# A change to a kernel

A Trainium2 kernel in raw Bass. Each change is traced through the code before it is run; then its result is given, and at the end why.

## The inputs

From the reference program:

~~~python
D_MODEL = 1024
BATCH = 1
SEQ = 1024
DEPTH = 1
DEC_BATCH = 8
DEC_SEQ = 8
PAST_LEN = 1024
PAGE_SIZE = 128
D_MIX = D_MODEL
HEAD_DIM = 64
H_GLA = (3 * D_MIX) // (8 * HEAD_DIM)
GLA_DK = HEAD_DIM // 2
GLA_DV = HEAD_DIM
GLA_LR = 16
GLA_GATE_NORM = 16.0
GLA_CHUNK = 64
GLA_W = H_GLA * GLA_DV
POOL_WIDTH = D_MIX // 4
POOL_WINDOWS = (2, 4, 8, 16)
POOL_GROUP = POOL_WIDTH // 4
POOL_HIST = 16 - 1
H_FOX = (3 * D_MIX) // (8 * HEAD_DIM)
FOX_W = H_FOX * HEAD_DIM
Q_BLOCK = 128
N_META = 16
EPS = 1e-6
SPLIT_SIZES = (H_GLA * GLA_DK, H_GLA * GLA_DK, GLA_W, GLA_LR, GLA_W,
               POOL_WIDTH, POOL_WIDTH,
               FOX_W, FOX_W, FOX_W, H_FOX, FOX_W)
D_IN = sum(SPLIT_SIZES)
SPLIT_IDX = tuple(sum(SPLIT_SIZES[:i + 1]) for i in range(len(SPLIT_SIZES) - 1))
kernel_name = "hymba_gla_pool_fox_step"
_drawn_inputs = setup_inputs
def setup_inputs(seed: int = 0) -> dict:
    key = jax.random.key(seed)
    ks = jax.random.split(key, 24)
    n_pages = PAST_LEN // PAGE_SIZE
    n_used = DEC_BATCH * n_pages
    n_phys = (n_used * 5) // 4
    nrm = jax.random.normal
    page_table = jax.random.permutation(ks[0], n_phys)[:n_used].reshape(DEC_BATCH, n_pages).astype(jnp.int32)
    fox_bias_base = jnp.linspace(1.0, 4.0, H_FOX)[None, :]
    return {
        "x_prompt": nrm(ks[1], (BATCH, SEQ, D_MODEL), jnp.float32),
        "x_sample": nrm(ks[2], (DEC_BATCH, DEC_SEQ, D_MODEL), jnp.float32),
        "cache_fox_k": nrm(ks[3], (DEPTH, n_phys, PAGE_SIZE, H_FOX, HEAD_DIM), jnp.float32),
        "cache_fox_v": nrm(ks[4], (DEPTH, n_phys, PAGE_SIZE, H_FOX, HEAD_DIM), jnp.float32),
        "cache_fox_logf": jax.nn.log_sigmoid(2.0 + 0.5 * nrm(ks[5], (DEPTH, n_phys, PAGE_SIZE, H_FOX), jnp.float32)),
        "state_gla": 0.5 * nrm(ks[6], (DEPTH, DEC_BATCH, H_GLA, GLA_DK, GLA_DV), jnp.float32),
        "state_pool": nrm(ks[7], (DEPTH, DEC_BATCH, POOL_HIST, POOL_WIDTH), jnp.float32),
        "page_table": page_table,
        "meta_tokens": nrm(ks[8], (N_META, D_MODEL), jnp.float32),
        "norm_pre": 1.0 + 0.05 * nrm(ks[9], (DEPTH, D_MODEL), jnp.float32),
        "norm_post": 1.0 + 0.05 * nrm(ks[10], (DEPTH, D_MODEL), jnp.float32),
        "w_in": nrm(ks[11], (DEPTH, D_MODEL, D_IN), jnp.float32) * D_MODEL ** -0.5,
        "gla_w_up": nrm(ks[12], (DEPTH, GLA_LR, H_GLA * GLA_DK), jnp.float32) * GLA_LR ** -0.5,
        "gla_b_gate": 0.1 * nrm(ks[13], (DEPTH, H_GLA * GLA_DK), jnp.float32),
        "gla_norm": 1.0 + 0.05 * nrm(ks[14], (DEPTH, GLA_DV), jnp.float32),
        "pool_w": nrm(ks[15], (DEPTH, 4, POOL_GROUP, POOL_GROUP), jnp.float32) * POOL_GROUP ** -0.5,
        "pool_scale": 1.0 + 0.1 * nrm(ks[16], (DEPTH, POOL_WIDTH), jnp.float32),
        "fox_b_f": fox_bias_base + 0.3 * nrm(ks[17], (DEPTH, H_FOX), jnp.float32),
        "w_out": nrm(ks[18], (DEPTH, D_MIX, D_MODEL), jnp.float32) * D_MIX ** -0.5,
    }
def setup_inputs(seed=0):
    import zlib
    import numpy as np
    out = dict(_drawn_inputs(seed))
    spreads = {}
    factors = {'cache_fox_logf': 3.956}
    for name, (base, spread) in spreads.items():
        noise = np.random.default_rng([zlib.crc32(name.encode()), seed]).standard_normal(out[name].shape)
        drawn = base * np.exp(spread * noise) if base else spread * noise
        out[name] = __import__('jax').numpy.asarray(drawn.astype(out[name].dtype))
    for name, factor in factors.items():
        out[name] = (out[name] * factor).astype(out[name].dtype)
    return out
~~~

## The kernel

This version passes the check below. Parts that the changes do not touch are left out, as marked.

~~~python
from contextlib import ExitStack
import concourse.bass as bass
from concourse import mybir
F32 = mybir.dt.float32
F32R = mybir.dt.float32r
BF16 = mybir.dt.bfloat16
I32 = mybir.dt.int32
ALU = mybir.AluOpType
ACT = mybir.ActivationFunctionType
AX = mybir.AxisListType
P = 128
D = 1024
KT = D // P
SEQ, NMETA = 1024, 16
NB, TS = 8, 8
LP = NMETA + SEQ
NS = NB * TS
# ... lines 18 to 20 left out
H, HD = 6, 64
DK, DV = 32, 64
LR = 16
PAGE, NPAGE = 128, 8
PAST = PAGE * NPAGE
HIST = 15
CH = 64
NCH = SEQ // CH
EPS = 1e-6
GATE = 1.0 / 16.0
NEG = -1e30
# ... lines 32 to 34 left out
CHUNKS = [[(W_LR, 0, LR), (W_FF, 32, H)]]
# ... lines 36 to 44 left out
C_LF, C_GV, C_PV, C_GKA, C_GQA, C_QKB = 0, 1, 4, 6, 7, 8
C_FK, C_FQ, C_GG, C_PG, C_FG, C_FV = 9, 12, 15, 18, 20, 23
NCHUNK = len(CHUNKS)
GATES = list(range(C_GG, C_FG + 3))
GBLOCKS = [(NMETA + P * j, P) for j in range(NTILE)] + [(LP, NS), (0, NMETA)]
# ... lines 50 to 56 stand in the diff
    s[6] = [("pool", 1, i) for i in range(3)]
# ... lines 58 to 67 left out
    s[13] = [("meansq", i, q) for i in range(3) for q in range(3)]
# ... lines 69 to 83 stand in the diff
    order, given = [], 0
    def post(j, p):
        out = []
        for h in (2 * p, 2 * p + 1):
            out += [("R", ("probsT", j, h, i)) for i in range((j + 4) // 3)]
        return out + [("R", ("attend", j, p))]
# ... lines 90 to 120 left out
def build(nc, a, o):
    with ExitStack() as ctx:
        def sb(name, shape, dt=F32):
            return ctx.enter_context(nc.sbuf_tensor(name, shape, dt))
        def sem(name):
            return ctx.enter_context(nc.semaphore(name))
# ... lines 127 to 130 left out
        VR = sb("VR", [P, 10, 384])
        ident = sb("ident", [P, P])
        identb = sb("identb", [P, P], BF16)
        causal = sb("causal", [P, CH])
        causal_s = sb("causal_s", [NS, NS])
        same_seq = sb("same_seq", [NS, NB])
        page_before = sb("page_before", [NS, NS])
        pick_row = sb("pick_row", [P, H, P], BF16)
        mask_neg = sb("mask_neg", [P, P], BF16)
        pick_q = sb("pick_q", [TS, 96], BF16)
        mask_new = sb("mask_new", [TS, TS], BF16)
        block_mean = sb("block_mean", [P, P])
        pool_w = sb("pool_w", [P, 2, P])
        negF = sb("negF", [P, LP], BF16)
        small = sb("small", [P, 44])
        gpre = small[:, 0:8]
        bgate = small[:, 8:10]
        gnorm = small[:, 10:11]
        pscale = small[:, 11:13]
        eps = small[:, 13:14]
        one = small[:, 14:15]
        ssq = small[:, 15:24]
# ... lines 153 to 155 left out
        zstat = small[:, 38:40]
        head_of = small[:, 40:44]
        bfox = sb("bfox", [H, 1])
        w_up = sb("w_up", [LR, H * DK])
# ... lines 160 to 212 left out
        xg = RA[:, 0:3 * D].rearrange("p (a k t) -> p a k t", a=3, k=KT)
        squares = RA[:, 3 * D:4 * D]
        rstd, refine = RA[:, 4 * D:4 * D + 9], RA[:, 4 * D + 9:4 * D + 18]
        at = 2 * NPAGE * 384
        sprobT = [sprobT0[:, :, :], RA[:, at:at + 9 * H * TS].rearrange("p (g q) -> p g q", q=H * TS)]
        v_new = q_odd[0:TS, :].rearrange("p (a n) -> p a n", a=2)
# ... lines 219 to 225 stand in the diff
        d_out = sem("d_out")
        d_pool_out, d_state_out, d_k_out = sem("d_pool_out"), sem("d_state_out"), sem("d_k_out")
        d_k, d_v = [sem("d_k0"), sem("d_k1")], [sem("d_v0"), sem("d_v1")]
        d_bias = [sem("d_bias0"), sem("d_bias1")]
        d_wo = [sem("d_wo0"), sem("d_wo1")]
        d_post, d_xres, d_y = sem("d_post"), sem("d_xres"), sem("d_y")
        consts_set, pool_step = sem("consts_set"), sem("pool_step")
        wz = sem("wz")
        sq_done, rms_done, xs_done = sem("sq_done"), sem("rms_done"), sem("xs_done")
        xt_full, xg_done, xhi_done, xlo_done = sem("xt_full"), sem("xg_done"), sem("xhi_done"), sem("xlo_done")
        xlo_dve = sem("xlo_dve")
        whi_done, wlo_done = sem("whi_done"), sem("wlo_done")
        in_full = sem("in_full")
        in_free = [sem("in_free0"), sem("in_free1")]
        ring_full = sem("ring_full")
        ring_free = [sem("ring_free0"), sem("ring_free1")]
        s_full = sem("s_full")
        s_free = [sem("s_free0"), sem("s_free1")]
        act_step, dve_step = sem("act_step"), sem("dve_step")
        abs_done, ln_done, b_done, e_done, kd_sub, kd_exp = (
            sem("abs_done"), sem("ln_done"), sem("b_done"), sem("e_done"), sem("kd_sub"), sem("kd_exp"))
        zf_done, negF_done, page_scanned, fnew_done = sem("zf_done"), sem("negF_done"), sem("page_scanned"), sem("fnew_done")
        kb_moved = sem("kb_moved")
        qheads_done = sem("qheads_done")
        pool_done, kdseq_done, s0_scaled = sem("pool_done"), sem("kdseq_done"), sem("s0_scaled")
        osq_done, orstd_done, o_normed = sem("osq_done"), sem("orstd_done"), sem("o_normed")
        gexp_done, gated = sem("gexp_done"), sem("gated")
        sbias_zero, fprob_done, srows_zero = sem("sbias_zero"), sem("fprob_done"), sem("srows_zero")
# ... lines 254 to 258 left out
        zstat_done, z_done, y_done = sem("zstat_done"), sem("z_done"), sem("y_done")
# ... lines 260 to 286 left out
        def s_ready(eng, user):
            eng.wait_ge(s_full, SF[user] + 1)
# ... lines 289 to 298 left out
        def probsT_drain(eng, key, copy):
# ... lines 300 to 309 left out
        def x_low(eng, i):
            eng.wait_ge(xhi_done, i + 1)
            for r0, r1, col in xcols(XORDER[i]):
                ins = eng.tensor_tensor(xl[:, :, col:col + r1 - r0], xg[:, i % 3, :, r0:r1],
# ... lines 314 to 319 stand in the diff
        W_COUNT = []
        for c in range(NCHUNK):
            W_COUNT.append((W_COUNT[c - 2] if c >= 2 else 0) + 16 * len(CHUNKS[c]))
        @block.sync
        def _(sp):
# ... lines 325 to 330 left out
            def load_w(c):
# ... lines 332 to 336 left out
                for col, at_, n in CHUNKS[c]:
# ... lines 338 to 345 stand in the diff
                    sp.wait_ge(xs_done, 9)
                    sp.wait_ge(xt_full, 9)
                    sp.dma_start(hist_rows, a["state_pool"][0].rearrange("b t c -> (b t) c")).then_inc(d_hist, 16)
                if c == 3:
# ... lines 350 to 356 left out
                    for b in range(NB):
                        sp.dma_start(nf_d[b, :, 0:PAST].rearrange("h (g k) -> g h k", k=PAGE),
                                     page_F[NPAGE * b:NPAGE * b + NPAGE]).then_inc(d_nf, 16)
# ... lines 360 to 462 left out
        def _(pool):
            g = pool
            n = [0]
            def link(ins):
                n[0] += 1
                ins.then_inc(pool_step, 1)
# ... lines 469 to 519 stand in the diff
                if c >= 2:
# ... lines 521 to 528 stand in the diff
            link(g.memset(reset, 1.0))
            link(g.memset(reset[:, 0:1], 0.0))
            link(g.memset(reset[:, NMETA:LP].rearrange("p (c t) -> p c t", t=CH)[:, :, 0:1], 0.0))
            link(g.memset(reset[:, LP:NT].rearrange("p (c t) -> p c t", t=TS)[:, :, 0:1], 0.0))
            g.memset(ones_row, 1.0).then_inc(consts_set, 1)
            w_low(1)
            g.wait_ge(d_idx, 16)
# ... lines 536 to 542 stand in the diff
# ... lines 543 to 545 left out
            for b in range(NB):
# ... lines 547 to 551 left out
                elif b >= 2:
                    drained(g, ("s_attend", b - 2))
# ... lines 554 to 570 left out
        def _(act):
            n = [0]
            def link(ins):
# ... lines 574 to 595 stand in the diff
# ... lines 596 to 600 left out
            def w_high(c):
                if c >= NCHUNK:
# ... lines 603 to 617 left out
            def drain(key):
# ... lines 619 to 624 stand in the diff
                                   bias=bgate[0:r, g:g + 1]).then_inc(freed(key), 1)
# ... lines 626 to 640 left out
                elif kind == "pool":
# ... lines 642 to 646 left out
                    act.activation(Y[:, 3 + i, col:col + m], src[:, 0:m], ACT.Copy,
                                   scale=pscale[:, i:i + 1]).then_inc(freed(key), 1)
# ... lines 649 to 673 left out
                elif kind in ("k_rows", "fv_rows"):
                    t = key[1]
                    dst = k_out if kind == "k_rows" else VR
# ... lines 677 to 681 left out
            def store(c):
# ... lines 683 to 701 left out
                elif C_FQ <= c < C_FQ + 3:
# ... lines 703 to 705 left out
                    act.activation(thirds(QK[:, 3 + c - C_FQ, :]), src, ACT.Copy, scale=HD ** -0.5).then_inc(done, 1)
                elif c in GATES:
# ... lines 708 to 711 left out
                    act.activation(thirds(gtmp[GATES.index(c) % 2]), src, ACT.Exp, scale=-1.0).then_inc(gexp_done, 1)
                elif C_FV <= c < C_FV + 3:
                    act.wait_ge(in_full, c + 1)
                    if c == C_FV:
# ... lines 716 to 722 stand in the diff
                        drained(act, ("gate", 0, t))
# ... lines 724 to 727 left out
                    for z, t in parts:
# ... lines 729 to 740 stand in the diff
                        act.activation(ebend[0:r, g, :], ebend[0:r, g, :], ACT.Exp, scale=GATE).then_inc(kd_exp, 1)
# ... lines 742 to 746 left out
                if c == 13:
                    for q in range(3):
                        drained(act, ("meansq", 2, q))
                    for i in range(3):
                        act.activation(E[:, 3 + i, NMETA:NT], E[:, 3 + i, NMETA:NT], ACT.Exp,
                                       scale=-0.5).then_inc(orstd_done, 1)
# ... lines 753 to 758 left out
            def softmax_exp(user):
                if user[0] == "seq":
                    b = user[1]
                    act.wait_ge(smax_done, b + 1)
                    act.activation(sprob[:, b % 2, :], sprob[:, b % 2, :], ACT.Exp, bias=nmax[0:96, b % 2:b % 2 + 1],
                                   accum_out=rsum[0:96, b % 2:b % 2 + 1]).then_inc(sexp_done, 1)
                elif user[0] == "fox":
                    _, j, h = user
                    m = NMETA + P * (j + 1)
                    u = UI[user]
                    act.wait_ge(fmax_done, u + 1)
                    if u >= 3:
                        _, pj, ph = UNITS[u - 3]
                        act.wait_ge(ring_full, RI[("probsT", pj, ph, (pj + 4) // 3 - 1)] + 1)
                    act.activation(prob[:, u % 3, 0:m], s_slot(user)[:, 0:m], ACT.Exp,
                                   bias=nmax[:, 2 + u % 2:3 + u % 2],
                                   accum_out=rsum[:, 2 + u % 2:3 + u % 2]).then_inc(s_free[slot_of(user)], 1)
                else:
                    t = user[1]
                    n_ = PROJ.index(t)
                    m = P if t < NTILE else NS
                    s_ready(act, user)
# ... lines 781 to 788 stand in the diff
                act.wait_ge(d_wo[k % 2], 16 * (k // 2 + 1))
                act.activation(woh[:, k, :], wo_raw[:, k % 2, :], ACT.Copy).then_inc(wohi_done, 1)
            def y_high(n_):
# ... lines 792 to 796 left out
                else:
                    drained(act, ("s_outT", NB - 1))
# ... lines 799 to 803 left out
            wo_next, pending, samples_over = 0, [], False
            for kind, key in PLAN:
                if kind == "S":
                    if key[0] == "proj":
                        y_high(PROJ.index(key[1]))
                    if not (key[0] == "fox" and key[2] % 2):
                        for user in pending:
                            softmax_exp(user)
                        pending = []
                    pending.append(key)
                    if samples_over and key[0] == "fox" and not key[2] % 2:
# ... lines 815 to 820 stand in the diff
# ... lines 821 to 824 left out
                elif key == ("s_outT", NB - 1):
                    samples_over = True
            for user in pending:
                softmax_exp(user)
        @block.vector
        def _(dve):
            n = [0]
            def link(ins):
# ... lines 833 to 847 stand in the diff
                m = n_of(XORDER[i])
# ... lines 849 to 869 stand in the diff
                    dve.wait_ge(ring_full, RI[("out", j - 2)] + 1)
                for g, r, n_ in ((0, P, 4), (1, 64, 2)):
                    ins = dve.tensor_tensor(q_heads[j % 2][0:r, 4 * g:4 * g + n_, 0:m],
                                            E[0:r, g, c0:c0 + m][:, None, :].to_broadcast([r, n_, m]),
                                            head_of[0:r, 0:n_, None].to_broadcast([r, n_, m]), ALU.mult)
                ins.then_inc(qheads_done, 1)
            def drain(key):
                kind = key[0]
                if kind == "page_prefix":
                    src = ring_ready(dve, key)
                    dve.wait_ge(page_scanned, H)
                    dve.scalar_tensor_tensor(out=page_F, in0=page_F, scalar=-1.0,
                                             in1=src[0:NS, 0:H, None].to_broadcast([NS, H, PAGE]),
                                             op0=ALU.mult, op1=ALU.subtract).then_inc(freed(key), 1)
# ... lines 884 to 974 left out
            def pool_windows(i):
# ... lines 976 to 985 left out
                def add(dst, src, r, w):
# ... lines 987 to 1001 left out
                for r, which, w in ends:
                    s = psA if which == "a" else psB
                    hs = hA if which == "a" else hB
                    dve.scalar_tensor_tensor(out=psA[r, NMETA:LP], in0=s[r, NMETA:LP], scalar=1.0 / w,
                                             in1=pv[r, NMETA:LP], op0=ALU.mult, op1=ALU.subtract)
                    ins = dve.scalar_tensor_tensor(out=psA[r, LP:NT].rearrange("p (b t) -> p b t", t=TS),
                                                   in0=hs[r, :, HIST:HX], scalar=1.0 / w, in1=hx[i][r, :, HIST:HX],
                                                   op0=ALU.mult, op1=ALU.subtract)
                ins.then_inc(pool_done, 1)
# ... lines 1011 to 1018 stand in the diff
# ... lines 1019 to 1023 left out
                    dve.wait_ge(consts_set, 2)
                    for g, r in ((0, P), (1, 64)):
                        b = E[0:r, 4 + g, :]
                        link(dve.tensor_tensor_scan(b, reset[0:r, :], E[0:r, g, :], 0.0, ALU.mult, ALU.add))
                        dve.tensor_copy(ebend[0:r, g, 0:1], b[:, NMETA - 1:NMETA])
                        dve.tensor_copy(ebend[0:r, g, 1:17, None],
                                        b[:, NMETA:LP].rearrange("p (c t) -> p c t", t=CH)[:, :, CH - 1:CH])
                        link(dve.tensor_copy(ebend[0:r, g, 17:25, None],
                                             b[:, LP:NT].rearrange("p (c t) -> p c t", t=TS)[:, :, TS - 1:TS]))
# ... lines 1033 to 1039 stand in the diff
                            b = E[0:r, 4 + g, s:e_].rearrange("p (c t) -> p c t", t=w)
# ... lines 1041 to 1047 stand in the diff
                                                  op1=ALU.subtract))
                    link(dve.tensor_copy(negF[32:32 + H, :], r1))
# ... lines 1050 to 1056 stand in the diff
                                               ALU.mult, ALU.add).then_inc(page_scanned, 1)
                if c == C_QKB:
# ... lines 1059 to 1061 left out
                    dve.wait_ge(ring_full, RI[("pool", 1, 2)] + 1)
# ... lines 1063 to 1068 stand in the diff
                    dve.wait_ge(d_fl, 16)
# ... lines 1070 to 1072 left out
                if c == 13:
                    dve.wait_ge(orstd_done, 3)
                    for i in range(3):
                        y = Y[:, i, NMETA:NT]
                        dve.scalar_tensor_tensor(out=y, in0=y, scalar=gnorm[:, 0:1], in1=E[:, 3 + i, NMETA:NT],
                                                 op0=ALU.mult, op1=ALU.mult).then_inc(o_normed, 1)
# ... lines 1079 to 1114 left out
            def finish(user):
                if user[0] == "seq":
                    b = user[1]
                    u = b % 2
                    dve.wait_ge(sexp_done, b + 1)
                    link(dve.reciprocal(rinv[0:96, u:u + 1], rsum[0:96, u:u + 1]))
                    dve.tensor_scalar(sprob[:, u, :], sprob[:, u, :], rinv[0:96, u:u + 1], None, ALU.mult
                                      ).then_inc(sprob_done, 1)
                elif user[0] == "fox":
                    u = UI[user]
                    m = NMETA + P * (user[1] + 1)
                    s_emptied(dve, user)
                    link(dve.reciprocal(rinv[:, 2 + u % 2:3 + u % 2], rsum[:, 2 + u % 2:3 + u % 2]))
                    dve.tensor_scalar(prob[:, u % 3, 0:m], prob[:, u % 3, 0:m], rinv[:, 2 + u % 2:3 + u % 2], None,
                                      ALU.mult).then_inc(fprob_done, 1)
                else:
                    t = user[1]
                    n_ = PROJ.index(t)
                    m = P if t < NTILE else NS
# ... lines 1134 to 1139 stand in the diff
                    s_emptied(dve, user)
                    dve.wait_ge(d_xres, 16 * (n_ + 1))
                    dve.tensor_tensor(zout[0:m, :], zout[0:m, :], xres[0:m, :], ALU.add).then_inc(y_done, 1)
            pending = []
            for kind, key in PLAN:
                if kind == "S":
                    if not (key[0] == "fox" and key[2] % 2):
                        for user in pending:
                            finish(user)
                        pending = []
# ... lines 1150 to 1155 stand in the diff
                    dve.tensor_copy(kT[:, b % 2, :, PAGE * g:PAGE * g + PAGE],
# ... lines 1157 to 1159 left out
                elif key[0] in ("s_probsT_a", "s_probsT_b"):
# ... lines 1161 to 1185 left out
                elif key[0] == "attend":
# ... lines 1187 to 1189 left out
                    dve.tensor_tensor(y, y, src[:, 0:P], ALU.mult).then_inc(freed(key), 1)
            for user in pending:
                finish(user)
# ... lines 1193 to 1199 stand in the diff
                    mh, ml = rhs_of(k)
# ... lines 1201 to 1204 left out
            def x_transposes(i):
                t = XORDER[i]
                u = 4 + 2 * (i % 2)
                m = n_of(t)
                pe.wait_ge(xs_done, i + 1)
                if i >= 2:
                    pe.wait_ge(xg_done, i - 1)
                for k in range(KT):
                    ins = pe.transpose(PS[:, u + k // 4, P * (k % 4):P * (k % 4) + m],
                                       xrows[0:m, t, P * k:P * k + P], ident[0:m, 0:m])
                ins.then_inc(xt_full, 1)
            def project_in(c):
# ... lines 1217 to 1222 left out
                jobs = SIDE[c - 1] if c else []
# ... lines 1224 to 1233 stand in the diff
                        high, low = wh[:, c % 2, k, :], wl[:, c % 2, k, :]
                        pe.matmul(out, high, xh[:, k, cols], start=(k == 0), stop=False)
                        pe.matmul(out, high, xl[:, k, cols], start=False, stop=False)
                        ins = pe.matmul(out, low, xh[:, k, cols], start=False, stop=(k == KT - 1))
# ... lines 1238 to 1243 stand in the diff
                        given = max(given, upto)
            def side(key):
                kind = key[0]
                out = ring_take(pe, key)
                if kind == "gate":
# ... lines 1249 to 1254 stand in the diff
                elif kind == "logf_rows":
                    pe.wait_ge(b_done, 1)
                    for t in range(9):
                        m = P if t < NTILE else NMETA + NS
# ... lines 1259 to 1269 stand in the diff
                        ins = pe.transpose(out[0:m, P * i:P * i + P], Y[:, i, col:col + m], ident[:, :])
# ... lines 1271 to 1280 left out
                elif kind == "pool":
# ... lines 1282 to 1284 left out
                    pe.wait_ge(d_poolw, 16 * 4)
# ... lines 1286 to 1320 left out
                elif kind == "out":
# ... lines 1322 to 1325 left out
                    for h in range(H):
                        rows = slice(64 * (h % 2), 64 * (h % 2) + 64)
                        dst = out[rows, P * (h // 2):P * (h // 2) + P]
# ... lines 1329 to 1364 left out
                elif kind in ("k_rows", "fv_rows"):
                    t = key[1]
                    src = QK if kind == "k_rows" else E
                    last = C_FK if kind == "k_rows" else C_FV
# ... lines 1369 to 1379 left out
            def page_kT(key):
# ... lines 1381 to 1535 left out
~~~

## The check

Each version is built for the chip and then run in the instruction-level simulator with its race detector on. The run must end, and the outputs must be finite and agree with the reference within bounds. A version can fail by a data race, a semaphore race, a deadlock, NaN or inf, wrong values, a read of memory that it has not written, or a refusal by the build. The simulator fills memory that was never written with NaN and refuses most reads of bytes that still belong to an earlier tile. The race detector takes semaphore waits and drains, with what follows from them, as order. Queue order serves between TensorE's matmuls and transposes, except in the row-tile case below; on another engine it does not order a compute instruction's write after an earlier compute instruction's read, whatever the distance. It also counts as data races, when nothing orders them, two engines on one PSUM bank and 32-partition quadrant, reads included; two matmuls from different row tiles of one tiling mode into one bank and quadrant; and two Pool instructions in which different Q7 cores both read or both write the same 16 partitions, the cores being counted from each operand's start partition. A wait on an engine's compute instruction covers its earlier compute instructions. Most reads of SBUF or PSUM bytes last written under another tensor's name are refused, padding included.

## Change 1, to the kernel above

~~~diff
--- before.py
+++ after.py
@@ -50,7 +50,7 @@
 PIECES = [(NMETA, SLOT), (NMETA + SLOT, SLOT), (NMETA + 2 * SLOT, NT - NMETA - 2 * SLOT)]
 def side_jobs():
     s = {c: [] for c in range(NCHUNK)}
-    s[1] = [("gate", g, t) for g in range(2) for t in range(3)]
+    s[0] = [("gate", g, t) for g in range(2) for t in range(3)]
     s[3] = [("logf_rows",), ("page_prefix",)]
     s[4] = [("v_rows", b) for b in range(10)] + [("hist",), ("pool_last", 0)]
     s[5] = [("pool_last", 1)] + [("pool", 0, i) for i in range(3)]
@@ -69,15 +69,15 @@
     s[14] = [("k_rows", t) for t in range(9)]
     s[25] = [("fv_rows", t) for t in range(9)]
     return s
-FIRST_STEP = {4: 2, 5: 12, 6: 12}
+FIRST_STEP = {4: 2, 5: 14, 6: 12, 8: 6, 13: 10}
 SIDE = side_jobs()
 def plan():
     units = [(j, p) for j in range(NTILE) for p in range(3)]
     steps = []
     for b in range(NB):
-        steps += [("R", ("page_kT", b, g)) for g in range(NPAGE)] + [("S", ("seq", b))]
-        if b:
-            steps += [("R", (k, b - 1)) for k in ("s_probsT_a", "s_probsT_b", "s_attend", "s_outT")]
+        keys = [("R", ("page_kT", b, g)) for g in range(NPAGE)]
+        before = [("R", (k, b - 1)) for k in ("s_probsT_a", "s_probsT_b", "s_attend", "s_outT")] if b else []
+        steps += keys[:3] + before[:1] + keys[3:5] + before[1:2] + keys[5:] + before[2:3] + [("S", ("seq", b))] + before[3:]
     tail = [("R", (k, NB - 1)) for k in ("s_probsT_a", "s_probsT_b", "s_attend", "s_outT")]
     last = 3 * SAMPLES_END
     weight = [j + 2 for j, _ in units[1:last]]
@@ -219,7 +219,7 @@
         s_rows = VR[0:96, 9, 0:P]
         nf_d = nc.dram_tensor("minus_F", [NB, H, PAST + TS], F32, kind="Internal").ap()
         d_x = [sem(f"d_x{t}") for t in range(9)]
-        d_const, d_poolw = sem("d_const"), sem("d_poolw")
+        d_gpre, d_const, d_poolw = sem("d_gpre"), sem("d_const"), sem("d_poolw")
         d_w = [sem("d_w0"), sem("d_w1")]
         d_hist, d_idx, d_lf, d_ptab = sem("d_hist"), sem("d_idx"), sem("d_lf"), sem("d_ptab")
         d_nf, d_fl, d_s0 = sem("d_nf"), sem("d_fl"), sem("d_s0")
@@ -314,6 +314,12 @@
                                         xh[:, :, col:col + r1 - r0].bitcast(F32), ALU.subtract)
             return ins
         XORDER = [NTILE] + list(range(NTILE))
+        DVE_LOW = (4, 8)
+        def x_low_done(eng, i):
+            on_dve = sum(x <= i for x in DVE_LOW)
+            eng.wait_ge(xlo_done, i + 1 - on_dve)
+            if on_dve:
+                eng.wait_ge(xlo_dve, on_dve)
         block = ctx.enter_context(nc.Block())
         wdst = wr[:, :, :, :]
         w_src = a["w_in"][0].rearrange("(k p) n -> p k n", p=P)
@@ -338,8 +344,20 @@
                     sp.dma_start(wr[:, c % 2, :, at_:at_ + n], w_src[:, :, col:col + n]).then_inc(d_w[c % 2], 16)
             for i, t in enumerate(XORDER):
                 load_x(t)
+                if i == 1:
+                    with nc.allow_non_contiguous_dma(reason="one value per partition"):
+                        sp.dma_start(gpre[:, :], a["norm_pre"][0].rearrange("(k p) -> p k", p=P)).then_inc(d_gpre, 16)
                 if i == 3:
                     load_w(0)
+            for dst, src in ((bgate[:, 0:1], a["gla_b_gate"][0, 0:P].rearrange("(p a) -> p a", a=1)),
+                             (bgate[0:64, 1:2], a["gla_b_gate"][0, P:].rearrange("(p a) -> p a", a=1)),
+                             (gnorm[0:DV, :], a["gla_norm"][0].rearrange("(p a) -> p a", a=1)),
+                             (gnorm[DV:P, :], a["gla_norm"][0].rearrange("(p a) -> p a", a=1)),
+                             (pscale[:, :], a["pool_scale"][0].rearrange("(i p) -> p i", p=P)),
+                             (bfox[:, :], a["fox_b_f"][0].rearrange("(p a) -> p a", a=1)),
+                             (w_up[:, :], a["gla_w_up"][0])):
+                with nc.allow_non_contiguous_dma(reason="small vectors, one value per partition"):
+                    sp.dma_start(dst, src).then_inc(d_const, 16)
             load_w(1)
             def outputs(c):
                 if c == 1:
@@ -469,51 +487,19 @@
                 g.wait_ge(pool_step, n[0])
             link(g.memset(wr[:, 0, :, :], 0.0))
             g.memset(eps[:, :], EPS).then_inc(wz, 1)
-            def keep(ap, pattern, base, mult, fill=0.0, op=ALU.is_ge):
-                link(g.affine_select(out=ap, in_=ap, compare_op=op, fill=fill, base=base, pattern=pattern,
-                                     channel_multiplier=mult))
+            def keep(ap, pattern, base, mult, fill=0.0, op=ALU.is_ge, last=False):
+                ins = g.affine_select(out=ap, in_=ap, compare_op=op, fill=fill, base=base, pattern=pattern,
+                                      channel_multiplier=mult)
+                if last:
+                    ins.then_inc(consts_set, 1)
+                else:
+                    link(ins)
             g.dma_start(pidx[:, :], a["page_table"].rearrange("b (g a) -> (b g) a", a=1)).then_inc(d_idx, 16)
             g.dma_start(ptab[:, :], a["page_table"].rearrange("(a b) g -> a (b g)", a=1)).then_inc(d_ptab, 16)
             link(g.memset(one[:, :], 1.0))
             for m in (ident, identb):
                 link(g.memset(m[:, :], 0.0))
-                keep(m[:, :], [[-1, P]], 0, 1, 1.0, ALU.not_equal)
-            link(g.memset(block_mean[:, :], 0.0))
-            for r in (slice(0, 64), slice(64, P)):
-                link(g.memset(block_mean[r, r], 1.0 / DV))
-            link(g.memset(causal[:, :], 1.0))
-            keep(causal[:, :], [[1, CH]], CH, -1)
-            keep(causal[0:CH, :], [[1, CH]], 0, -1)
-            link(g.memset(causal_s[:, :], 1.0))
-            cs = causal_s[:, :].rearrange("p (b t) -> p b t", t=TS)
-            keep(cs, [[TS, NB], [1, TS]], 0, -1)
-            keep(cs, [[-TS, NB], [0, TS]], 0, 1)
-            link(g.memset(same_seq[:, :], 1.0))
-            keep(same_seq[:, :], [[-TS, NB]], 0, 1)
-            keep(same_seq[:, :], [[TS, NB]], TS - 1, -1)
-            link(g.memset(head_of[:, :], 1.0))
-            keep(head_of[:, :], [[-DK, 4]], 0, 1)
-            keep(head_of[:, :], [[DK, 4]], DK - 1, -1)
-            link(g.memset(page_before[:, :], 1.0))
-            pb = page_before[:, :].rearrange("p (b g) -> p b g", g=NPAGE)
-            keep(pb, [[-NPAGE, NB], [0, NPAGE]], 0, 1)
-            keep(pb, [[NPAGE, NB], [1, NPAGE]], -1, -1)
-            link(g.memset(pick_row[:, :, :], 0.0))
-            for q in range(3):
-                keep(pick_row[:, :, :], [[-1, H], [0, P]], -32 * q, 1, 1.0, ALU.not_equal)
-            link(g.memset(mask_neg[:, :], 0.0))
-            keep(mask_neg[:, :], [[-1, P]], 0, 1, NEG)
-            link(g.memset(mask_new[:, :], 0.0))
-            keep(mask_new[:, :], [[-1, TS]], 0, 1, NEG)
-            link(g.memset(pick_q[:, :], 0.0))
-            pq = pick_q[:, :].rearrange("p (h i q) -> p h i q", i=4, q=TS)[:, :, 0:2, :]
-            keep(pq, [[0, 3], [0, 2], [1, TS]], 0, -1, 1.0, ALU.not_equal)
-            link(g.memset(pool_w[:, :, :], 0.0))
-            link(g.memset(negF[:, :], 0.0))
-            g.memset(one[:, :], 1.0).then_inc(consts_set, 1)
-            for i in range(4):
-                r = slice(64 * (i % 2), 64 * (i % 2) + 64)
-                g.dma_start(pool_w[r, i // 2, r], a["pool_w"][0, i]).then_inc(d_poolw, 16)
+                keep(m[:, :], [[-1, P]], 0, 1, 1.0, ALU.not_equal, last=m is identb)
             def w_low(c):
                 g.wait_ge(d_w[c % 2], W_COUNT[c])
                 g.wait_ge(whi_done, c + 1)
@@ -521,8 +507,9 @@
                     g.wait_ge(in_full, c - 1)
                 g.tensor_tensor(wl[:, c % 2], wr[:, c % 2], wh[:, c % 2].bitcast(F32), ALU.subtract
                                 ).then_inc(wlo_done, 1)
-            for i in range(0, 9, 2):
-                x_low(g, i).then_inc(xlo_done, 1)
+            for i in range(9):
+                if i not in DVE_LOW:
+                    x_low(g, i).then_inc(xlo_done, 1)
                 if i == 2:
                     w_low(0)
             g.wait_ge(xt_full, 9)
@@ -536,7 +523,43 @@
             g.indirect_dma_start(QK[0:NS, 3, 0:PAGE * H], None,
                                  a["cache_fox_logf"][0].rearrange("g p h -> g (p h)"),
                                  bass.IndirectOffsetOnAxis(ap=pidx[:, 0:1], axis=0)).then_inc(d_lf, 16)
-            for c in range(2, NCHUNK):
+            link(g.memset(pool_w[:, :, :], 0.0))
+            for i in range(4):
+                r = slice(64 * (i % 2), 64 * (i % 2) + 64)
+                g.dma_start(pool_w[r, i // 2, r], a["pool_w"][0, i]).then_inc(d_poolw, 16)
+            link(g.memset(negF[:, :], 0.0))
+            link(g.memset(page_before[:, :], 1.0))
+            pb = page_before[:, :].rearrange("p (b g) -> p b g", g=NPAGE)
+            keep(pb, [[-NPAGE, NB], [0, NPAGE]], 0, 1)
+            keep(pb, [[NPAGE, NB], [1, NPAGE]], -1, -1)
+            link(g.memset(head_of[:, :], 1.0))
+            keep(head_of[:, :], [[-DK, 4]], 0, 1)
+            keep(head_of[:, :], [[DK, 4]], DK - 1, -1)
+            link(g.memset(causal[:, :], 1.0))
+            keep(causal[:, :], [[1, CH]], CH, -1)
+            keep(causal[0:CH, :], [[1, CH]], 0, -1, last=True)
+            w_low(2)
+            link(g.memset(causal_s[:, :], 1.0))
+            cs = causal_s[:, :].rearrange("p (b t) -> p b t", t=TS)
+            keep(cs, [[TS, NB], [1, TS]], 0, -1)
+            keep(cs, [[-TS, NB], [0, TS]], 0, 1)
+            link(g.memset(same_seq[:, :], 1.0))
+            keep(same_seq[:, :], [[-TS, NB]], 0, 1)
+            keep(same_seq[:, :], [[TS, NB]], TS - 1, -1)
+            link(g.memset(block_mean[:, :], 0.0))
+            for r in (slice(0, 64), slice(64, P)):
+                link(g.memset(block_mean[r, r], 1.0 / DV))
+            link(g.memset(pick_row[:, :, :], 0.0))
+            for q in range(3):
+                keep(pick_row[:, :, :], [[-1, H], [0, P]], -32 * q, 1, 1.0, ALU.not_equal)
+            link(g.memset(mask_neg[:, :], 0.0))
+            keep(mask_neg[:, :], [[-1, P]], 0, 1, NEG)
+            link(g.memset(mask_new[:, :], 0.0))
+            keep(mask_new[:, :], [[-1, TS]], 0, 1, NEG)
+            link(g.memset(pick_q[:, :], 0.0))
+            pq = pick_q[:, :].rearrange("p (h i q) -> p h i q", i=4, q=TS)[:, :, 0:2, :]
+            keep(pq, [[0, 3], [0, 2], [1, TS]], 0, -1, 1.0, ALU.not_equal, last=True)
+            for c in range(3, NCHUNK):
                 w_low(c)
             g.wait_ge(in_full, NCHUNK)
             g.memset(q_diag[:, :, :, :], 0.0).then_inc(qdiag_zero, 1)
@@ -574,22 +597,13 @@
                 n[0] += 1
                 ins.then_inc(act_step, 1)
                 act.wait_ge(act_step, n[0])
-            for dst, src in ((gpre[:, :], a["norm_pre"][0].rearrange("(k p) -> p k", p=P)),
-                             (bgate[:, 0:1], a["gla_b_gate"][0, 0:P].rearrange("(p a) -> p a", a=1)),
-                             (bgate[0:64, 1:2], a["gla_b_gate"][0, P:].rearrange("(p a) -> p a", a=1)),
-                             (gnorm[0:DV, :], a["gla_norm"][0].rearrange("(p a) -> p a", a=1)),
-                             (gnorm[DV:P, :], a["gla_norm"][0].rearrange("(p a) -> p a", a=1)),
-                             (pscale[:, :], a["pool_scale"][0].rearrange("(i p) -> p i", p=P)),
-                             (bfox[:, :], a["fox_b_f"][0].rearrange("(p a) -> p a", a=1)),
-                             (w_up[:, :], a["gla_w_up"][0])):
-                with nc.allow_non_contiguous_dma(reason="small vectors, one value per partition"):
-                    act.dma_start(dst, src).then_inc(d_const, 16)
             def x_squares(t):
                 act.wait_ge(d_x[t], 16 if t < NTILE else 32)
                 m = n_of(t)
                 act.activation(squares[0:m, :], xrows[0:m, t, :], ACT.Square,
                                accum_out=ssq[0:m, t:t + 1]).then_inc(sq_done, 1)
                 act.wait_ge(sq_done, XORDER.index(t) + 1)
+                act.activation(refine[0:m, t:t + 1], ssq[0:m, t:t + 1], ACT.Identity, bias=eps[0:m, :], scale=1.0 / D)
                 act.activation(rstd[0:m, t:t + 1], ssq[0:m, t:t + 1], ACT.Sqrt, bias=eps[0:m, :], scale=1.0 / D
                                ).then_inc(rms_done, 1)
             def x_high(i):
@@ -619,6 +633,8 @@
                 kind = key[0]
                 if kind == "gate":
                     _, g, t = key
+                    if (g, t) == (0, 0):
+                        act.wait_ge(d_const, 16 * 7)
                     r = P if g == 0 else 64
                     src = ring_ready(act, key)
                     act.activation(E[0:r, g, TH * t:TH * t + TH], src[0:r, 0:TH], ACT.Identity,
@@ -716,7 +732,7 @@
                         act.wait_ge(d_k_out, 16 * 10)
                     act.activation(thirds(E[:, c - C_FV, :]), src, ACT.Copy).then_inc(done, 1)
             def extra(c):
-                if c == 1:
+                if c == 0:
                     act.wait_ge(zf_done, 1)
                     for t in range(3):
                         drained(act, ("gate", 1, t))
@@ -729,12 +745,12 @@
                         link(act.activation(t, t, ACT.Exp, scale=-1.0))
                     for (z, t), r in zip(parts, (P, 64, H)):
                         act.activation(t, t, ACT.Ln, bias=one[0:r, :]).then_inc(ln_done, 1)
-                if c == 2:
+                if c == 1:
                     act.wait_ge(b_done, 1)
                     for g, r in ((0, P), (1, 64)):
                         act.activation(E[0:r, g, :], E[0:r, 4 + g, :], ACT.Exp, scale=GATE)
                         act.activation(E[0:r, 2 + g, :], E[0:r, 4 + g, :], ACT.Exp, scale=-GATE).then_inc(e_done, 1)
-                if c == 3:
+                if c == 2:
                     act.wait_ge(kd_sub, 1)
                     for g, r in ((0, P), (1, 64)):
                         act.activation(E[0:r, 4 + g, :], E[0:r, 4 + g, :], ACT.Exp, scale=GATE)
@@ -781,8 +797,9 @@
                     if n_:
                         act.wait_ge(d_y, 16 * n_)
                     link(act.activation(zout[0:m, :], s_slot(user)[0:m, 0:D], ACT.Square, accum_out=zstat[0:m, 0:1]))
-                    link(act.activation(zstat[0:m, 0:1], zstat[0:m, 0:1], ACT.Ln, bias=eps[0:m, :], scale=1.0 / D))
-                    act.activation(zstat[0:m, 1:2], zstat[0:m, 0:1], ACT.Exp, scale=-0.5).then_inc(zstat_done, 1)
+                    act.activation(small[0:m, 24:25], zstat[0:m, 0:1], ACT.Identity, bias=eps[0:m, :], scale=1.0 / D)
+                    act.activation(zstat[0:m, 1:2], zstat[0:m, 0:1], ACT.Sqrt, bias=eps[0:m, :], scale=1.0 / D
+                                   ).then_inc(zstat_done, 1)
             def wo_high(k):
                 if k == 0:
                     drained(act, ("s_outT", NB - 1))
@@ -815,6 +832,8 @@
                         for k in range(wo_next, min(wo_next + 2, KT)):
                             wo_high(k)
                         wo_next = min(wo_next + 2, KT)
+                elif key[0] == "s_probsT_a" and ("seq", key[1]) in pending:
+                    softmax_exp(pending.pop())
                 elif key[0] == "page_kT" and drains_on_act(key):
                     _, b, g = key
                     src = ring_ready(act, key)
@@ -833,15 +852,16 @@
                 n[0] += 1
                 ins.then_inc(dve_step, 1)
                 dve.wait_ge(dve_step, n[0])
+            def rsqrt(r, f):
+                link(dve.reciprocal(r, r))
+                link(dve.scalar_tensor_tensor(out=f, in0=f, scalar=r, in1=r, op0=ALU.mult, op1=ALU.mult))
+                link(dve.tensor_scalar(f, f, -0.5, 1.5, ALU.mult, ALU.add))
             def x_scale(i):
                 t = XORDER[i]
                 m = n_of(t)
                 dve.wait_ge(rms_done, i + 1)
-                v, r, f = (x[0:m, t:t + 1] for x in (ssq, rstd, refine))
-                link(dve.reciprocal(r, r))
-                link(dve.tensor_scalar(v, v, 1.0 / D, EPS, ALU.mult, ALU.add))
-                link(dve.scalar_tensor_tensor(out=f, in0=v, scalar=r, in1=r, op0=ALU.mult, op1=ALU.mult))
-                link(dve.tensor_scalar(f, f, -0.5, 1.5, ALU.mult, ALU.add))
+                r, f = (x[0:m, t:t + 1] for x in (rstd, refine))
+                rsqrt(r, f)
                 dve.tensor_scalar(xrows[0:m, t, :], xrows[0:m, t, :], r, f, ALU.mult, ALU.mult
                                   ).then_inc(xs_done, 1)
             def x_pre(i):
@@ -849,21 +869,18 @@
                 u = 4 + 2 * (i % 2)
                 dve.wait_ge(xt_full, i + 1)
                 if i >= 3:
-                    if i % 2:
-                        dve.wait_ge(xlo_done, (i - 3) // 2 + 1)
-                    else:
-                        dve.wait_ge(xlo_dve, (i - 4) // 2 + 1)
+                    x_low_done(dve, i - 3)
                 src = PS[:, u:u + 2, :].rearrange("p b (k t) -> p (b k) t", t=P)[:, :, 0:m]
                 dve.tensor_tensor(xg[:, i % 3, :, 0:m], src, gpre[:, :, None].to_broadcast([P, KT, m]), ALU.mult
                                   ).then_inc(xg_done, 1)
-            dve.wait_ge(d_const, 16 * 8)
+            dve.wait_ge(d_gpre, 16)
             x_scale(0)
             for i in range(9):
                 if i + 1 < 9:
                     x_scale(i + 1)
                 x_pre(i)
-                if i % 2 == 0 and i:
-                    x_low(dve, i - 1).then_inc(xlo_dve, 1)
+                if i - 1 in DVE_LOW or i == 8:
+                    x_low(dve, i if i == 8 else i - 1).then_inc(xlo_dve, 1)
             def split_heads(j):
                 c0, m = GBLOCKS[j]
                 if j >= 2:
@@ -1011,8 +1028,8 @@
             def extra(c):
                 if c == 0:
                     chunk_stored(dve, C_LF)
+                    dve.wait_ge(d_const, 16 * 7)
                     dve.tensor_scalar(logf, logf, bfox[:, 0:1], None, ALU.add).then_inc(zf_done, 1)
-                if c == 1:
                     dve.wait_ge(abs_done, 3)
                     dve.wait_ge(zf_done, 1)
                     parts = [(E[:, 0, :], E[:, 2, :]), (E[0:64, 1, :], E[0:64, 3, :]), (logf, ftmp)]
@@ -1033,7 +1050,7 @@
                     dve.tensor_tensor_scan(f_sum[:, :], reset[0:H, LP:NT], logf[:, LP:NT], 0.0, ALU.mult, ALU.add
                                            ).then_inc(b_done, 1)
                     link(dve.tensor_tensor_scan(fcum[:, 0:LP], ones_row[0:H, :], logf[:, 0:LP], 0.0, ALU.mult, ALU.add))
-                if c == 2:
+                if c == 1:
                     dve.wait_ge(e_done, 2)
                     for g, r in ((0, P), (1, 64)):
                         for s, e_, c0, c1, w in ((0, NMETA, 0, 1, NMETA), (NMETA, LP, 1, 17, CH), (LP, NT, 17, 25, TS)):
@@ -1041,7 +1058,8 @@
                             ins = dve.tensor_tensor(b, ebend[0:r, g, c0:c1, None].to_broadcast([r, c1 - c0, w]), b,
                                                     ALU.subtract)
                     ins.then_inc(kd_sub, 1)
-                if c == 3:
+                if c == 2:
+                    dve.wait_ge(consts_set, 3)
                     f, r1 = fcum[:, 0:LP], ftmp[:, 0:LP]
                     link(dve.tensor_scalar(negF[0:H, :], f, -1.0, None, ALU.mult))
                     link(dve.scalar_tensor_tensor(out=r1, in0=f, scalar=-1.0, in1=negF[0:H, :], op0=ALU.mult,
@@ -1050,7 +1068,6 @@
                     link(dve.tensor_copy(f, negF[32:32 + H, :]))
                     link(dve.tensor_tensor(r1, r1, f, ALU.subtract))
                     dve.tensor_copy(negF[64:64 + H, :], r1).then_inc(negF_done, 1)
-                if c == 2:
                     dve.wait_ge(d_lf, 16)
                     for h in range(H):
                         dve.tensor_tensor_scan(page_F[:, h, :], ones_row[:, 0:PAGE], page_lf[:, :, h], 0.0,
@@ -1063,6 +1080,8 @@
                     dve.memset(aT[:, :, :, :], 0.0)
                     split_heads(0)
                     split_heads(1)
+                if c == C_PV:
+                    dve.wait_ge(consts_set, 4)
                 if c in (C_PV, C_PV + 1):
                     pool_windows(c - C_PV)
                 if c == C_PV + 1:
@@ -1134,6 +1153,8 @@
                     dve.wait_ge(zstat_done, n_ + 1)
                     if n_ == 0:
                         dve.wait_ge(d_post, 16)
+                    rsqrt(zstat[0:m, 1:2], small[0:m, 24:25])
+                    link(dve.tensor_scalar(zstat[0:m, 1:2], zstat[0:m, 1:2], small[0:m, 24:25], None, ALU.mult))
                     dve.scalar_tensor_tensor(out=zout[0:m, :], in0=s_slot(user)[0:m, 0:D], scalar=zstat[0:m, 1:2],
                                              in1=gpost[0:m, :], op0=ALU.mult, op1=ALU.mult
                                              ).then_inc(s_free[slot_of(user)], 1)
@@ -1150,6 +1171,8 @@
                     pending.append(key)
                     row_max(key)
                     continue
+                if key[0] == "s_probsT_a" and ("seq", key[1]) in pending:
+                    finish(pending.pop())
                 if key[0] == "page_kT" and not drains_on_act(key):
                     _, b, g = key
                     src = ring_ready(dve, key)
@@ -1193,7 +1216,6 @@
         @block.tensor
         def _(pe):
             pe.wait_ge(consts_set, 1)
-            pe.wait_ge(d_const, 16 * 8)
             def product(out, parts, rhs_of):
                 for k in range(KT):
                     sh, sl = parts(k)
@@ -1224,10 +1246,7 @@
                 steps, first, given = 3 * KT, FIRST_STEP.get(c - 1, 3), 0
                 for t in range(3):
                     if c == 0:
-                        for i in ((), (6, 7, 8), ())[t]:
-                            x_transposes(i)
-                        pe.wait_ge(xlo_done, (2, 4, 5)[t])
-                        pe.wait_ge(xlo_dve, (2, 3, 4)[t])
+                        x_low_done(pe, (3, 6, 8)[t])
                     cols = slice(TH * t, TH * t + TH)
                     out = PS[:, 3 * (c % 2) + t, 0:TH]
                     for k in range(KT):
@@ -1238,6 +1257,8 @@
                         if (t, k) == (2, KT - 1):
                             ins.then_inc(in_full, 1)
                         step = KT * t + k + 1
+                        if c == 0 and step in (2, 6, 10):
+                            x_transposes(6 + (step - 2) // 4)
                         upto = max(0, len(jobs) * (step - first) // (steps - first)) if step > first else 0
                         for key in jobs[given:upto]:
                             side(key)
@@ -1249,6 +1270,7 @@
                     _, g, t = key
                     if (g, t) == (0, 0):
                         chunk_stored(pe, C_LF)
+                        pe.wait_ge(d_const, 16 * 7)
                     m = P if g == 0 else 64
                     ins = pe.matmul(out[0:m, 0:TH], w_up[:, P * g:P * g + m], glr[:, TH * t:TH * t + TH],
                                     start=True, stop=True)
@@ -1259,11 +1281,13 @@
                         ins = pe.transpose(out[0:m, H * t:H * t + H], logf[:, P * t:P * t + m], ident[0:H, 0:H])
                 elif kind == "page_prefix":
                     pe.wait_ge(page_scanned, H)
+                    pe.wait_ge(consts_set, 3)
                     ins = pe.matmul(out[0:NS, 0:H], page_before[:, :], page_F[:, :, PAGE - 1], start=True, stop=True)
                 elif kind == "v_rows":
                     b = key[1]
                     col, m = GBLOCKS[b]
                     if b == 0:
+                        pe.wait_ge(consts_set, 4)
                         chunk_stored(pe, C_GV + 1)
                         chunk_stored(pe, C_GV + 2)
                     for i in range(3):
~~~

### Trace

1. The hunks in order.
 - `s[1]` gate jobs become `s[0]`.
 - `FIRST_STEP` gains entries, and the sample steps of `plan()` are interleaved.
 - Semaphore `d_gpre` is new. `DVE_LOW` and `x_low_done` are new.
 - SP issues gpre and seven small vectors.
 - Pool constants are split around `consts_set` 1..4. Pool `x_low` takes 7 of 9 blocks, and `for c in range(3, NCHUNK)` follows an early `w_low(2)`.
 - ACT loses its constant DMAs, fills `refine`, waits for `d_const`, and shifts `extra` down by one. The post norm uses Sqrt with `small[:, 24:25]`. An early `softmax_exp` is added.
 - DVE gains `rsqrt`, the new `x_low` schedule, shifted `extra`, new waits and an early `finish`.
 - PE loses its `d_const` wait, spreads transposes 6..8 over chunk 0, and gains waits.

2. Are the `x_low` counts right? Pool does i = 0,1,2,3,5,6,7. DVE does 4 at loop i=5 (`i - 1 in DVE_LOW`) and 8 at `i == 8`. `x_low_done(3)` waits xlo_done 4 (0,1,2,3). `x_low_done(6)` waits 6 and xlo_dve 1 (0,1,2,3,5,6 and 4). `x_low_done(8)` waits 7 and 2. All match. `x_pre(7)` needs block 4, issued by DVE two trips earlier. `x_pre(8)` needs block 5: xlo_done 5, xlo_dve 1. The xg slot i%3 is therefore free each time.

3. Do the column thirds need no more? NT=1104, TH=368. Third 0 holds the 16 meta tokens and prompt 0..351, so tiles 0..2, i up to 3. Third 1 ends at prompt 719, tile 5, i=6. Third 2 needs i=8. The waits `(3, 6, 8)[t]` fit.

4. Can PE wait for a transpose it has not issued? Steps 2, 6, 10 issue i = 6, 7, 8. Third 1 begins at step 9, needing block 6, transposed at step 2. Third 2 begins at step 17, after step 10. `x_transposes(8)` waits xg_done 7, which needs transpose 6 only. `x_pre(6)` needs block 3 on Pool, which sits behind `w_low(0)` and so behind `w_high(0)`. Where ACT issues `w_high(0)` is left out. The old code already needed it before `x_pre(6)`, since PE issued transpose 6 inside chunk 0 there too. Banks: transposes use 4..7 and chunk 0 uses 0..2, so the open accumulation groups keep their bits; the Trainium skill's PSUM page confines a first matmul's clearing to its bank and quadrants. Chunk 1 uses 3..5; `x_low_done(8)` puts `x_pre(8)` before it through xlo_dve 2.

5. Is every moved vector waited for? The SP list has seven entries, and readers wait 16*7, the full total, so shared completion increments cannot be met early. Readers: `w_up` on PE at gate (0,0), `bgate` on ACT at drain (0,0), `bfox` on DVE before `logf`. `pscale` (ACT) and `gnorm` (DVE) are read later on engines that already waited. `gpre` has its own semaphore, waited before `x_pre`. Closed.

6. Constants. `consts_set` rises by identb (1), `ones_row` (2), causal (3), pick_q (4), all Pool in order. PE's wait for 1 covers ident and identb. `one` is set before them; ACT's Ln reads it after `zf_done`, which follows PE's chunk 0, which follows consts_set 1. `reset` is covered by 2. `negF` and `page_before` precede 3: DVE waits 3 at c==2, PE at page_prefix. The rest precede 4: DVE waits at c==4, PE at `v_rows` b==0, in chunk 5. Block_mean, pick_row, masks and pick_q serve later jobs. `head_of` is first printed in use at C_QKB=8. `pool_w` is linked before its DMAs, with `d_poolw` waited.

7. Do the unlinked `last` operations clash on Pool cores? Each starts at partition 0 and the next Pool operation (`x_low`, `w_low`) writes other memory. The half-tile `block_mean` writes that start at 64 stay linked. No clash among the printed lines.

8. Does moving the gates to `SIDE[0]` cycle? PE runs them in chunk 1 after step 3, waiting for chunk 0's store only. ACT `extra(0)` needs zf_done and its own gate drains. DVE `extra(0)` raises zf_done before waiting abs_done 3, then scans and raises b_done. Its wait for consts_set 2 needs Pool past `xt_full` 9, already true. ACT `extra(1)` takes b_done, DVE `extra(1)` takes e_done, ACT `extra(2)` takes kd_sub. Pool `w_low(2)` waits in_full 1 and whi_done 3, neither of which depends on consts_set 4. The chain runs forward. In DVE c==2, negF now precedes the page scan; page_prefix is in chunk 4, after it.

9. Is `refine` right and ordered? ACT Identity writes mean+eps after the sq_done wait; Sqrt then raises rms_done, which covers the earlier Identity. `rsqrt` computes r=1/r, f=f·r·r, f=1.5−0.5f, each linked, and the scale multiplies r and f. That is the same Newton step as before.

10. The post norm: zstat column 0 is linked before Identity and Sqrt. Column 1 then becomes r, times f, linked before use. The next projection waits for `d_y`, after DVE's y_done, so column 24 is reused in order. Does column 24 belong to something? ssq ends at 24, zstat starts at 38, and the three definitions between are left out; nmax, rsum and rinv need at least 12 of those 14 columns. Even if nmax began there, its columns 0 and 1 serve `seq`, and the first y_high waits for the samples' end, so an overlap would be late. This remains unseen.

11. Plan reordering: at b=1 the order is kT 0..2, s_probsT_a(0), kT 3..4, s_probsT_b(0), kT 5..7, s_attend(0), S seq 1, s_outT(0). PE's probsT needs sprob_done 1 before S seq 1 flushes pending. Both engines now run exp and finish at s_probsT_a, popping the entry. A seq key is appended after a flush, so pop takes it unless an odd fox head follows it without its even one; the units hold head pairs, so that does not appear. DVE's finish waits sexp_done, ACT's exp waits smax_done, from row_max issued at the earlier S. No cycle. If a fox S intervened, pending no longer holds seq and nothing pops. sprob slots alternate b%2: row_max(2) comes after s_probsT(0), whose readers were drained by DVE itself. For b=7, the tail meets seq 7 either flushed or in pending, both handled. s_attend(b) still follows s_outT(b-1), so the single s_rows is safe.

12. FIRST_STEP: at step 24 the fraction is 1 for any first, so every job is issued; PE's order still equals the ring's order from SIDE.

13. Weighing: the riskiest new access is the probabilities read by early s_probsT_a, closed by `softmax_exp(pending.pop())` and `finish(pending.pop())`. Column 24 and `w_high(0)`'s place are unseen. No printed line gives a failure, so the forecast is that the check passes.

Verdict before the run: it passes the check (chance of passing: 75 in 100).

### Result

The version passed the check.

## Why change 1 passed

A near version failed with a data race:

~~~text
RaceCondition: Single-core race (core 0)
READ(small) without proper synchronization with prior op WRITE(small) which is Pool instruction #68, but this READ is only synchronized with Pool instructions through #30.
Prior Instruction I-1388 :  PL Memset wait:S[pool_step]>=40 out=[dt.float32@small_set+14:[[44, 128], [1, 1]]] mode=Const constant=1065353216  update:S[consts_set]++1
Current Instruction I-2540 : ACT Activation wait:S[act_step]>=3 out=[dt.float32@RA_set+2208:[[6624, 128], [1, 1104]]] in=[dt.float32@RA_set+2208:[[6624, 128], [1, 1104]], dt.float32@small_set+14:[[44, 128], [1, 1]], 1, 0] func=ActivationFunctionType.Ln  update:S[ln_done]++1
~~~

From that version to this one (the hunks that bear on the fault; 2 others are left out):

~~~diff
--- before.py
+++ after.py
@@ -488,7 +488,11 @@
             link(g.memset(wr[:, 0, :, :], 0.0))
             g.memset(eps[:, :], EPS).then_inc(wz, 1)
-            def keep(ap, pattern, base, mult, fill=0.0, op=ALU.is_ge):
-                link(g.affine_select(out=ap, in_=ap, compare_op=op, fill=fill, base=base, pattern=pattern,
-                                     channel_multiplier=mult))
+            def keep(ap, pattern, base, mult, fill=0.0, op=ALU.is_ge, last=False):
+                ins = g.affine_select(out=ap, in_=ap, compare_op=op, fill=fill, base=base, pattern=pattern,
+                                      channel_multiplier=mult)
+                if last:
+                    ins.then_inc(consts_set, 1)
+                else:
+                    link(ins)
             g.dma_start(pidx[:, :], a["page_table"].rearrange("b (g a) -> (b g) a", a=1)).then_inc(d_idx, 16)
             g.dma_start(ptab[:, :], a["page_table"].rearrange("(a b) g -> a (b g)", a=1)).then_inc(d_ptab, 16)
@@ -496,6 +500,5 @@
             for m in (ident, identb):
                 link(g.memset(m[:, :], 0.0))
-                keep(m[:, :], [[-1, P]], 0, 1, 1.0, ALU.not_equal)
-            g.memset(one[:, :], 1.0).then_inc(consts_set, 1)
+                keep(m[:, :], [[-1, P]], 0, 1, 1.0, ALU.not_equal, last=m is identb)
             def w_low(c):
                 g.wait_ge(d_w[c % 2], W_COUNT[c])
@@ -535,6 +538,5 @@
             link(g.memset(causal[:, :], 1.0))
             keep(causal[:, :], [[1, CH]], CH, -1)
-            keep(causal[0:CH, :], [[1, CH]], 0, -1)
-            g.memset(one[:, :], 1.0).then_inc(consts_set, 1)
+            keep(causal[0:CH, :], [[1, CH]], 0, -1, last=True)
             w_low(2)
             link(g.memset(causal_s[:, :], 1.0))
@@ -557,6 +559,5 @@
             link(g.memset(pick_q[:, :], 0.0))
             pq = pick_q[:, :].rearrange("p (h i q) -> p h i q", i=4, q=TS)[:, :, 0:2, :]
-            keep(pq, [[0, 3], [0, 2], [1, TS]], 0, -1, 1.0, ALU.not_equal)
-            g.memset(one[:, :], 1.0).then_inc(consts_set, 1)
+            keep(pq, [[0, 3], [0, 2], [1, TS]], 0, -1, 1.0, ALU.not_equal, last=True)
             for c in range(3, NCHUNK):
                 w_low(c)
~~~

The easiest place to break was the split of the Pool constants into stages. The near version raised `consts_set` by repeating `g.memset(one[:, :], 1.0).then_inc(consts_set, 1)` after three of the batches. That rewrites `one` late, while ACT reads it as the Ln bias: `act.activation(t, t, ACT.Ln, bias=one[0:r, :])`. The message names this pair: a Pool Memset of `small_set+14`, updating `consts_set`, is Pool instruction #68, while the ACT Ln is synchronized only through Pool #30.

The passing version sets `one` once, in `link(g.memset(one[:, :], 1.0))`, and hangs the increments on the batch's last `affine_select` through `last=True`. Ln comes after `act.wait_ge(zf_done, 1)`, which DVE raises only once chunk 0 is stored. PE computes that chunk after `pe.wait_ge(consts_set, 1)`, so the linked memset is ordered before the read. Storing the same 1.0 again is still an unordered write under the check's rule.

Change 1 also adds the early `softmax_exp(pending.pop())` and `finish(pending.pop())`. With the interleaved `plan()`, PE's `s_probsT_a` can come before the next `S`, at which its probabilities would otherwise be finished. No run that gets that far without those lines is shown.

On a chip. No chip run of this version is shown, and a pass in the simulator leaves that open.

The trace in hindsight. The forecast was right. Step 6 decided it: `one` is set before ident and identb, and Ln follows `zf_done`, hence chunk 0 and `consts_set` 1. It did not say that the removed final memset of `one` was what could race. Step 11 closed the early flush, though the wait it gives PE's `s_probsT_a`, `sprob_done` 1, is on no printed line.

Step 12's "for any first" holds for any first below 24; the largest is 14, so the step stands. Step 8 is false in "waiting for chunk 0's store only": at gate (0, 0) PE also waits for `d_const`, as step 5 says. SP issues those DMAs before `load_w(1)`, so the conclusion stands. No step's conclusion is false.

Steps 4 and 10 rested on left-out lines, the place of `w_high(0)` and the owner of column 24. The pass settles both for the simulator: no deadlock and no race there.

To carry over. When constant setup is split into stages with a counted semaphore, check what each signalling instruction writes: a repeated memset used as a signal is a fresh write that readers released by an earlier count are not ordered with.
